# A change to a kernel

A Trainium2 kernel in raw Bass. Each change is traced through the code before it is run; then its result is given, and at the end why.

## The inputs

From the reference program:

~~~python
D_MODEL = 1024
BATCH = 1
SEQ = 256
DEPTH = 2
N_A_LAYERS = DEPTH // 2
N_B_LAYERS = DEPTH - N_A_LAYERS
MIX_W = D_MODEL
MEM_LEN = 256
MEM_HEADS = 4
MEM_HEAD_DIM = 64
MEM_W = MEM_HEADS * MEM_HEAD_DIM
SEQ_MIX_W = MIX_W - MEM_W
HGRN_EXPAND = 128
HGRN_HEADS = SEQ_MIX_W // HGRN_EXPAND
HGRN_DK = HGRN_EXPAND
HGRN_DV = SEQ_MIX_W // HGRN_HEADS
HGRN_CHUNK = 64
SB_HEAD_DIM = 64
SB_HEADS = SEQ_MIX_W // SB_HEAD_DIM
SB_BLOCK = 128
A_IN_W = 4 * SEQ_MIX_W + MEM_W
B_IN_W = SEQ_MIX_W + MEM_W
N_GROUPS = 4
EXPERTS_PER_GROUP = 4
N_EXPERTS = N_GROUPS * EXPERTS_PER_GROUP
TOP_K_IN_GROUP = 2
D_EXPERT = 256
DEEPNORM_ALPHA = (2 * DEPTH) ** 0.25
DEEPNORM_BETA = (8 * DEPTH) ** -0.25
LN_EPS = 1e-5
RMS_EPS = 1e-6
DEPTH_2 = 1
N_MIXERS = 2
N_ATTN_LAYERS = (DEPTH_2 + N_MIXERS - 1) // N_MIXERS
N_SSM_LAYERS = DEPTH_2 // N_MIXERS
ATTN_HEAD_DIM = 64
ATTN_HEADS = D_MODEL // ATTN_HEAD_DIM
Q_BLOCK = 128
SSM_EXPAND = 2
SSM_D_INNER = SSM_EXPAND * D_MODEL
SSM_HEAD_DIM = 64
def setup_inputs(seed=0):
    out = dict(first_inputs(seed))
    for name, value in second_inputs(seed + 1).items():
        if name != "x":
            out[name + "_2"] = value
    return out
def setup_inputs(seed=0):
    import zlib
    import numpy as np
    out = dict(_drawn_inputs(seed))
    spreads = {}
    factors = {'mem': 3.185,
     'a_gnorm': 8.0,
     'w_mem_kv': 3.141,
     'b_group': 8.0,
     'b_router': 8.0,
     'ln_mix_b_2': 2.844,
     'ffn_conv_b_2': 8.0,
     'ln_ffn_b_2': 2.956,
     'ple_b_gate_2': 24.108}
    for name, (base, spread) in spreads.items():
        noise = np.random.default_rng([zlib.crc32(name.encode()), seed]).standard_normal(out[name].shape)
        drawn = base * np.exp(spread * noise) if base else spread * noise
        out[name] = __import__('jax').numpy.asarray(drawn.astype(out[name].dtype))
    for name, factor in factors.items():
        out[name] = (out[name] * factor).astype(out[name].dtype)
    return out
~~~

## The kernel

This version passes the check below. Parts that the changes do not touch are left out, as marked.

~~~python
from contextlib import ExitStack
import concourse.bass as bass
from concourse import mybir
F32 = mybir.dt.float32
F32R = mybir.dt.float32r
I32 = mybir.dt.int32
I8 = mybir.dt.int8
ALU = mybir.AluOpType
ACT = mybir.ActivationFunctionType
AX = mybir.AxisListType.X
P = 128
D = 1024
T = 256
TB = T // P
# ... lines 15 to 21 left out
PAIRS = GROUPS // 2
PER_GROUP = 4
EXPERTS = GROUPS * PER_GROUP
FFN = 2816
FC = FFN // P
ALPHA = 4 ** 0.25
ALPHA_2 = 2 ** 0.25
LN_EPS = 1e-5
RMS_EPS = 1e-6
HG_SCALE = 128 ** -0.5
HD_SCALE = 0.125
NEG = -1e30
HALF = 2048
RING = 4
AHEAD = 3
LEVELS = (64, 32, 16, 8, 4, 2, 1)
STEPS = len(LEVELS) + 2
_sizes = [("A_F", 3), ("A_Q", 3), ("A_IG", 6), ("A_QM", 1), ("MK0", 1), ("MV0", 1),
          ("O0", 4), ("MK1", 1), ("MV1", 1), ("E0", 48), ("B_K", 3), ("B_V", 3), ("B_Q", 3), ("B_QM", 1), ("O1", 4), ("E1", 48),
          ("C_Q", 4), ("C_K", 4), ("C_V", 4), ("O2", 4), ("UP", 22), ("DN", 11), ("PP", 1), ("PG", 4)]
AT = {}
_n = 0
for _name, _k in _sizes:
    AT[_name] = _n
    _n += _k
HALVES = _n
GROUP_ORDER = [("G", 0, 0), ("G", 0, 1), ("G", 1, 0), ("G", 1, 1), ("G", 2, 0), ("G", 2, 1), ("D", 0, 0),
               ("G", 3, 0), ("G", 3, 1), ("D", 1, 0), ("D", 2, 0), ("D", 3, 0)]
G_AT = {0: 0, 1: 2, 2: 4, 3: 7}
D_AT = {0: 6, 1: 9, 2: 10, 3: 11}
PER_G = len(GROUP_ORDER)
UNITS = {}
_order = []
def _unit(name, h, n, banks, who):
    UNITS[name] = (h, n, banks, who)
    _order.append(name)
for _j in range(3):
    _unit(f"A_F{_j}", AT["A_F"] + _j, 1, [_j], "v")
for _j in range(3):
    _unit(f"A_Q{_j}", AT["A_Q"] + _j, 1, [(3 + _j) % 4], "a")
for _j, _w in enumerate("aaa"):
    _unit(f"A_IG{_j}", AT["A_IG"] + 2 * _j, 2, [[2, 3], [0, 1], [2, 3]][_j], _w)
_unit("A_QM", AT["A_QM"], 1, [0], "a")
_unit("MK0", AT["MK0"], 1, [1], "a")
_unit("MV0", AT["MV0"], 1, [2], "a")
_unit("O00", AT["O0"], 2, [0, 1], "v")
_unit("O01", AT["O0"] + 2, 2, [2, 3], "v")
_unit("MK1", AT["MK1"], 1, [4], "a")
_unit("MV1", AT["MV1"], 1, [5], "a")
for _j in range(3):
    _unit(f"B_K{_j}", AT["B_K"] + _j, 1, [_j], "ava"[_j])
_unit("B_V0", AT["B_V"], 2, [0, 1], "av")
_unit("B_V1", AT["B_V"] + 2, 1, [2], "v")
for _j in range(3):
    _unit(f"B_Q{_j}", AT["B_Q"] + _j, 1, [[3, 0, 1][_j]], "ava"[_j])
_unit("B_QM", AT["B_QM"], 1, [2], "v")
_unit("O10", AT["O1"], 2, [0, 1], "v")
_unit("O11", AT["O1"] + 2, 2, [2, 3], "v")
for _j in range(4):
    _unit(f"C_Q{_j}", AT["C_Q"] + _j, 1, [_j], "avav"[_j])
for _j in range(4):
# ... lines 83 to 92 left out
    last = {}
# ... lines 94 to 97 left out
class Tally:
    def __init__(self, eng, sem):
        self.eng, self.sem, self.n, self.dyn = eng, sem, 0, None
# ... lines 101 to 104 left out
    def settle(self, but=0):
# ... lines 106 to 112 left out
    def leave(self, count):
        assert self.n - self.at == self.per, (self.n - self.at, self.per)
        self.n, self.dyn = self.at + self.per * count, None
def build(nc, a, out, FAST_LIMIT=P):
    ctx = ExitStack()
    with ctx:
# ... lines 119 to 121 left out
        def sem(name):
            if name not in sems:
                sems[name] = ctx.enter_context(nc.semaphore(name))
            return sems[name]
        raw = sb("raw", [P, RING, HALF])
# ... lines 127 to 135 left out
        perm = sb("perm", [P, TB, 2 * P], F32R)
        perm_t = sb("perm_t", [P, 2, T], F32R)
# ... lines 138 to 146 left out
        before = sb("before", [P, P])
# ... lines 148 to 172 left out
        slot_gate = sb("slot_gate", [P, 2, 4])
        arena = sb("arena", [P, 9216])
        psum = ctx.enter_context(nc.psum_tensor("psum", [P, 8, 512], F32))
# ... lines 176 to 193 left out
        hi_split = sem("hi_split")
        lo_split = sem("lo_split")
        half_used = sem("half_used")
# ... lines 197 to 205 left out
        def _(sp):
# ... lines 207 to 230 left out
            def experts(layer):
                nonlocal h
                assert h == AT[f"E{layer}"]
# ... lines 234 to 236 left out
                with sp.Fori(0, GROUPS) as g:
                    for n, (kind, j, half) in enumerate(GROUP_ORDER):
                        sp.wait_ge(lo_split, g * PER_G + (h + n - RING + 1))
# ... lines 240 to 248 left out
                h += GROUPS * PER_G
# ... lines 250 to 311 left out
            assert h == HALVES
# ... lines 313 to 322 left out
        def _(pool):
# ... lines 324 to 337 left out
            def keep(tile, op, fill, base, step, mult, n=P):
                own.did(pool.affine_select(out=tile, in_=tile, compare_op=op, fill=fill, base=base,
# ... lines 340 to 348 left out
            own.did(pool.iota(slot_no[:], pattern=[[1, P]], base=0, channel_multiplier=0,
# ... lines 350 to 352 left out
            for i, L in enumerate(LEVELS):
# ... lines 354 to 356 left out
                own.link(pool.affine_select(out=up, in_=up, compare_op=ALU.is_ge, fill=0.0, base=0,
                                            pattern=[[-2 * L, nb], [0, L]], channel_multiplier=1))
                own.link(pool.affine_select(out=up, in_=up, compare_op=ALU.is_ge, fill=0.0, base=L - 1,
# ... lines 360 to 362 left out
            own.link(pool.affine_select(out=dg, in_=dg, compare_op=ALU.is_equal, fill=0.0, base=0,
# ... lines 364 to 399 left out
        c_rows = perm[:].rearrange("p b t -> p (b t)")[:, 0:384]
# ... lines 401 to 406 left out
        A_HALVES = list(range(AT["A_IG"], AT["O0"]))
        N_STEPS = 3 * STEPS
        def decayed(st):
            p, i = divmod(st, STEPS)
            return (STEPS - 1) * p + min(i + 1, STEPS - 1)
        ends = {UNITS[u][0] + UNITS[u][1] - 1: u for u in _order}
        def mem_work(layer, h):
            return (ar(0, 4, 2, T) if layer == 0 else ar(6656, 2, 2, T))[:, h % 4 if layer == 0 else h % 2, :, :]
        B_UNITS = [("S", 0), ("S", 1), ("M", 0), ("S", 2), ("S", 3), ("M", 1), ("S", 4), ("S", 5)]
        C_UNITS = [("F", p) for p in range(8)]
        SLOTS = 4
        def slot(u):
            return 2 * (u % SLOTS)
        r_log = rt[:, 0:40].rearrange("p (b e) -> p b e", b=2)
        r_g = rt[:, 40:48].rearrange("p (b e) -> p b e", b=2)
        r_eq = rt[:, 48:56]
        r_cum = rt[:, 56:64]
        r_og = rt[:, 64:72].rearrange("p (b e) -> p b e", b=2)
        r_t16 = rt[:, 72:104].rearrange("p (b g e) -> p b g e", b=2, g=4)
        r_e = rt[:, 104:112].rearrange("p (b e) -> p b e", b=2)
        r_o1 = rt[:, 112:120].rearrange("p (b e) -> p b e", b=2)
        r_o2 = rt[:, 120:128].rearrange("p (b e) -> p b e", b=2)
        r_m = rt[:, 128:144].rearrange("p (n b) -> p n b", b=2)
        r_g4 = rt[:, 144:152].rearrange("p (b e) -> p b e", b=2)
        r_gate = rt[:, 160:192].rearrange("p (b g e) -> p b g e", b=2, g=4)
        r_pos = rt[:, 192:204].rearrange("p (n g) -> p n g", g=4)
        r_i4 = rt[:, 208:216].rearrange("p (b e) -> p b e", b=2)
# ... lines 434 to 440 stand in the diff
            return psum[:, 6 + c, :].rearrange("p (k t) -> p k t", t=P)
        def slots_x(v):
            return v.rearrange("p b (k t) -> p (b k) t", t=2 * P)
        def small_parts(part):
            both = [(r_w[:, l, :, part, :], small_w[:, l, :].rearrange("p (k e) -> p k e", k=KC)) for l in range(2)]
            return both + [(f_w[:, :, part, :], small_w[:, 2, 0:128].rearrange("p (k e) -> p k e", k=KC))]
        @block.tensor
        def _(pe):
            def mm(o, l, r, start, stop, skip=False):
                return pe.matmul(o, l, r, start=start, stop=stop, skip_group_check=skip)
            def free(name):
                for u in free_waits(name):
                    for who, s in (("a", drained_a), ("v", drained_v)):
                        if who in UNITS[u][3]:
                            pe.wait_ge(s, drained_by(u, who))
            def passes(hi, lo, whi, wlo):
                return ((hi, whi), (hi, wlo), (lo, whi))
            def fm_half(name, xh, xl, s=None):
                h, _, banks, _ = UNITS[name]
                free(name)
                pe.wait_ge(lo_split, h + 1)
                fm_products(h, banks[0], xh, xl, s)
            def fm_products(h, bank, xh, xl, s=None):
                wh, wl = (w_half(h, w).rearrange("p (k n) -> p k n", k=8) for w in (w_hi, w_lo))
                for c in range(2):
                    for k in range(KC):
                        if s is not None and c == 0 and k % 4 == 0:
# ... lines 468 to 472 left out
                last.then_inc(half_used, 1)
            def tm256(name, xh, xl):
# ... lines 475 to 484 left out
                last.then_inc(half_used, 1)
            def tm_half(h, half, banks, xh, xl):
# ... lines 487 to 494 left out
                last.then_inc(half_used, 1)
# ... lines 496 to 536 left out
            def a_step(st):
# ... lines 538 to 547 left out
                for hh in range(2):
                    if i == len(LEVELS):
                        last = mm(bank[:, P * hh:P * hh + P], x[:, hh, 0:P], x[:, hh, P:T], True, True)
                        continue
# ... lines 552 to 614 left out
            def project(layer, s):
# ... lines 616 to 618 left out
                for j in range(2):
                    tm_tile(f"O{layer}{j}", xt_hi, xt_lo, s)
# ... lines 621 to 635 left out
            def start_sums(c):
                for b in range(TB):
                    for i, x in enumerate((mt_hi, mt_lo)):
                        at = D * b + 512 * c
                        mm(psum[:, 2 * c + b, :], ident_r[:], x[:].rearrange("p k t -> p (k t)")[:, at:at + 512],
                           i == 0, False, skip=True)
            def experts(layer):
                s = {n: sem(f"{n}{layer}") for n in MOE_SEMS}
                base = AT[f"E{layer}"]
                zeros_row = zeros_r[:].rearrange("p (o n) -> p o n", o=1).to_broadcast([P, 4, P])
                small_logits(r_w[:, layer, :, :, :], 20, r_both, 6 + 6 * layer)
                pe.wait_ge(drained_v, drained_by(f"O{layer}1", "v"))
                pe.wait_ge(sem("x_rest"), layer + 1)
                start_sums(0)
                pe.wait_ge(sem("group_ready"), layer + 1)
                og = rt[:, 64:72]
                mm(psum[:, 5, 0:4], before[:], og[:, 0:4], True, True)
                mm(psum[:, 5, 4:8], ones[:], og[:, 0:4], True, False)
                mm(psum[:, 5, 4:8], before[:], og[:, 4:8], False, True)
                mm(psum[:, 5, 8:12], ones[:], og[:, 0:4], True, False)
                mm(psum[:, 5, 8:12], ones[:], og[:, 4:8], False, True).then_inc(sem("counted"), 1)
                start_sums(1)
                pe.wait_ge(sem("placed"), layer + 1)
                load = pe.value_load(load_max[0:1, 0:1], min_val=0, max_val=T)
                def gather(i):
                    pe.wait_ge(s["perm_ready"], i + 1)
                    for q in range(2):
# ... lines 663 to 668 stand in the diff
                        for k in range(4 * r, 4 * r + 4):
                            o = psum[:, 4 + k // 2, T * (k % 2):T * (k % 2) + T]
                            n = 0
                            for b in range(TB):
                                for x in (mt_hi, mt_lo):
                                    xv = x[:].rearrange("p k t -> p (k t)")
                                    last = mm(o, xv[:, D * b + P * k:D * b + P * k + P], perm[:, b, :],
# ... lines 676 to 690 stand in the diff
                        pe.wait_ge(s["y_lo"], of_group(i, q, n + 1, 2))
                        for b in range(TB):
                            for y in (xt_hi, xt_lo):
                                mm(psum[:, 2 * n + b, :], perm_t[:, q, P * b:P * b + P],
                                   y[:, 4 * n:4 * n + 4, P * q:P * q + P], False, False, skip=True)
                def group(i, q, dense):
                    nb = TB if dense else 1
                    e0 = 16 * layer
                    def gu_bank(j, b):
                        return 4 + 2 * (j % 2) + b if dense else 4 + j % 2
                    def gate_up(j):
                        if j >= 2:
                            pe.wait_ge(sem("ht_hi_ready"), of_group(i, q, e0 + j - 1, PER_GROUP))
                            pe.wait_ge(sem("ht_lo_ready"), of_group(i, q, e0 + j - 1, PER_GROUP))
                        for half in range(2):
                            if j == 0 and q == 0 and not dense:
                                pe.wait_ge(s["xg_hi"], i * 2 + (half + 1))
                                pe.wait_ge(s["xg_lo"], i * 2 + (half + 1))
                            h = base + G_AT[j] + half
                            pe.wait_ge(lo_split, of_group(i, q, h + 1, PER_G))
                            wh, wl = (w_half(h, w).rearrange("p (k n) -> p k n", k=4) for w in (w_hi, w_lo))
                            for b in range(nb):
                                for kk in range(4):
                                    k = 4 * half + kk
                                    at = P * b if dense else P * q
                                    ts = slice(at, at + P)
                                    for n, (x, w) in enumerate(passes(xt_hi[:, k, ts], xt_lo[:, k, ts],
# ... lines 718 to 720 left out
                            last.then_inc(half_used, 1)
                    def turn_h(j):
                        pe.wait_ge(sem("h_ready"), of_group(i, q, e0 + j + 1, PER_GROUP))
                        for f in range(2):
                            for b in range(nb):
                                last = pe.transpose(
                                    psum[:, gu_bank(j, 0), P * nb * f + P * b:P * nb * f + P * b + P],
                                    ex_h[:, j % 2, b, P * f:P * f + P], ident[:])
                        last.then_inc(sem("h_turned"), 1)
                    def down(j):
                        pe.wait_ge(sem("ht_hi_ready"), of_group(i, q, e0 + j + 1, PER_GROUP))
                        pe.wait_ge(sem("ht_lo_ready"), of_group(i, q, e0 + j + 1, PER_GROUP))
                        h = base + D_AT[j]
                        pe.wait_ge(lo_split, of_group(i, q, h + 1, PER_G))
                        wh, wl = (w_half(h, w).rearrange("p (k n) -> p k n", k=2) for w in (w_hi, w_lo))
                        for c in range(2):
                            for b in range(nb):
                                for f in range(2):
                                    ts = slice(P * b, P * b + P)
                                    for n, (x, w) in enumerate(passes(
                                            ht_hi[:, j % 2, f, ts], ht_lo[:, j % 2, f, ts],
                                            wh[:, f, 512 * c:512 * c + 512], wl[:, f, 512 * c:512 * c + 512])):
                                        if dense:
                                            last = mm(psum[:, 2 * c + b, :], x, w, False, False, skip=True)
                                        else:
                                            last = mm(psum[:, 6 + c, :], x, w, j == 0 and f == 0 and n == 0,
                                                      j == 3 and f == 1 and n == 2)
                            if c == 0 and j == 3 and not dense:
                                last.then_inc(s["y_sum"], 1)
                        last.then_inc(half_used, 1)
# ... lines 751 to 756 stand in the diff
                    turn_h(1)
                    down(0)
                    gate_up(3)
                    turn_h(2)
                    down(1)
                    turn_h(3)
                    down(2)
                    down(3)
                    if q and not dense:
                        scatter(i, 1)
                with pe.If(load < FAST_LIMIT + 1):
                    with pe.Fori(0, PAIRS) as i:
                        gather(i)
                        for q in range(2):
                            group(i, q, False)
                with pe.Else():
                    with pe.Fori(0, PAIRS) as i:
                        for q in range(2):
                            group(i, q, True)
                for q in range(4):
                    last = mm(psum[:, q, :], zeros_r[:], zeros_row, False, True, skip=True)
                last.then_inc(sem("moe_done"), 1)
            project(0, 4)
            fm_half("MK1", mt_hi, mt_lo)
            tm256("MV1", mt_hi, mt_lo)
            pe.wait_ge(drained_a, drained_by("MV1", "a"))
            turn_normed(6, 0)
# ... lines 784 to 914 left out
            with pe.Fori(0, FC // 4) as i:
                for j in range(2):
                    pe.wait_ge(sem("ff_free"), i * 2 + (j + 1))
                    up_pair(j, AT["UP"] + 2 * j, i)
            pe.wait_ge(sem("ff_free"), 11)
            up_pair(0, AT["UP"] + 20)
            def row_half(h, xh, xl, bank, first, last_one):
# ... lines 922 to 932 left out
                last.then_inc(half_used, 1)
# ... lines 934 to 958 left out
        def _(act):
            own = Tally(act, sem("act_own"))
            done = [0]
            def fn(o, i, f, **kw):
                return act.activation(o, i, f, **kw)
            def round_to(upto):
                while done[0] < min(upto, HALVES):
                    h = done[0]
                    act.wait_ge(raw_in[h % RING], 32 * (h // RING + 1))
                    if h >= RING:
                        act.wait_ge(half_used, h - RING + 1)
                    fn(w_half(h, w_hi), w_half(h, raw), ACT.Copy).then_inc(hi_split, 1)
                    done[0] += 1
            def used(h):
                round_to(h + 1 + AHEAD)
                act.wait_ge(half_used, h + 1)
            def split_set(s, n=4):
                act.wait_ge(tr_done, s + 1)
                dst, c0 = (mt_hi, 4 * (s - 2)) if s in (2, 3) else (mt_hi, 6) if s == 20 else (xt_hi, 4 * (s % 2))
                fn(dst[:, c0:c0 + n, :].rearrange("p k t -> p (k t)"),
                   psum[:, 4 + 2 * (s % 2):4 + 2 * (s % 2) + n // 2, :].rearrange("p b n -> p (b n)"), ACT.Copy)\
                    .then_inc(tr_hi, 1)
            def copy_unit(name, dst, bank, scale=1.0, f=ACT.Copy):
                used(UNITS[name][0] + UNITS[name][1] - 1)
# ... lines 983 to 995 left out
            for v, w in small_parts(0):
                last = fn(v, w, ACT.Copy)
# ... lines 998 to 1000 left out
            for j in range(3):
                used(AT["A_F"] + j)
# ... lines 1003 to 1014 left out
            def a_drain(name):
                if name == "A_IG0":
                    used(UNITS[name][0] + 1)
                    for b in range(TB):
                        last = fn(mixed[:, b, 0:512], psum[:, UNITS[name][2][b], :], ACT.Copy)
                    last.then_inc(drained_a, 1)
                elif name == "A_IG1":
                    used(UNITS[name][0] + 1)
                    for b in range(TB):
                        bank = psum[:, UNITS[name][2][b], :]
                        fn(mixed[:, b, 512:768], bank[:, 0:256], ACT.Copy)
                        last = fn(hg[:, b, 0:256], bank[:, 256:512], ACT.Silu)
                    last.then_inc(drained_a, 1)
                elif name == "A_IG2":
                    used(UNITS[name][0] + 1)
# ... lines 1030 to 1042 left out
            for n, h in enumerate(A_HALVES):
# ... lines 1044 to 1047 left out
                round_to(h + AHEAD)
# ... lines 1049 to 1057 left out
                              bias=peak[:, c:c + 1], accum_out=total[:, c:c + 1])
                last.then_inc(sem("mem_prob"), 1)
            def mem_pt(layer, h, bank):
                act.wait_ge(sem("mem_turned"), 4 * layer + h + 1)
                fn(mem_work(layer, h).rearrange("p m t -> p (m t)"), psum[:, bank, :], ACT.Copy)\
                    .then_inc(sem("mem_pt"), 1)
            for h in range(4):
                mem_exp(0, h, 4 + h)
            for p in range(3):
                act.wait_ge(sem("hg_out"), p + 1)
                fn(sq[:, p, :], psum[:, p, :], ACT.Square).then_inc(sem("squared"), 1)
            for h in range(4):
                mem_pt(0, h, 4 + h)
            def experts(layer):
                base, e0 = AT[f"E{layer}"], 16 * layer
                s = {n: sem(f"{n}{layer}") for n in MOE_SEMS}
                act.wait_ge(ln_done, 4 * layer + 2)
                fn(mt_hi[:].rearrange("p k t -> p (k t)"), x_res[:].rearrange("p b d -> p (b d)"), ACT.Copy)\
                    .then_inc(sem("x_rounded"), 1)
                act.wait_ge(sem("logits_t"), layer + 1)
                fn(logits_t[0:40, :], psum[0:40, 4, 0:T], ACT.Copy).then_inc(sem("logits_copied"), 1)
                act.wait_ge(sem("group_log"), layer + 1)
                fn(rt[:, 40:48], rt[:, 40:48], ACT.Exp).then_inc(sem("group_exp"), 1)
                act.wait_ge(sem("expert_log"), layer + 1)
                fn(rt[:, 104:112], rt[:, 104:112], ACT.Exp).then_inc(sem("expert_exp"), 1)
                act.preload_act_table_set("silu_and_others")
                round_to(base + 3)
# ... lines 1085 to 1100 stand in the diff
                    def rnd(upto):
                        while mark[0] < upto:
                            h = base + mark[0]
                            act.wait_ge(raw_in[h % RING],
                                        of_group(i, q, 32 * (h // RING + 1), 32 * PER_G // RING))
                            act.wait_ge(half_used, of_group(i, q, h - RING + 1, PER_G))
                            fn(w_half(h, w_hi), w_half(h, raw), ACT.Copy).then_inc(hi_split, 1)
                            mark[0] += 1
                    def used_g(n):
                        rnd(n + 1 + AHEAD)
                        act.wait_ge(half_used, of_group(i, q, base + n + 1, PER_G))
                    def gu_bank(j, b):
                        return 4 + 2 * (j % 2) + b if dense else 4 + j % 2
                    def silu(j):
                        used_g(G_AT[j] + 1)
                        if j >= 2:
                            act.wait_ge(sem("h_ready"), of_group(i, q, e0 + j - 1, PER_GROUP))
                        for b in range(nb):
                            last = fn(ex_s[:, j % 2, b, :], psum[:, gu_bank(j, b), 0:256], ACT.Silu)
                        last.then_inc(sem("silu_ready"), 1)
                    def h_round(j):
                        act.wait_ge(sem("h_turned"), of_group(i, q, e0 + j + 1, PER_GROUP))
                        if j >= 2:
                            act.wait_ge(half_used, of_group(i, q, base + D_AT[j - 2] + 1, PER_G))
                        fn(ht_hi[:, j % 2, :, 0:P * nb],
                           psum[:, gu_bank(j, 0), 0:2 * P * nb].rearrange("p (f t) -> p f t", f=2), ACT.Copy)\
                            .then_inc(sem("ht_hi_ready"), 1)
# ... lines 1128 to 1136 left out
                    rnd(PER_G + 2)
                    if not dense:
                        for c in range(2):
                            if c:
                                act.wait_ge(half_used, of_group(i, q, base + 12, PER_G))
                            else:
                                act.wait_ge(s["y_sum"], of_group(i, q, 1, 1))
                            fn(xt_hi[:, 4 * c:4 * c + 4, P * q:P * q + P], y_tile(c), ACT.Copy)\
                                .then_inc(s["y_hi"], 1)
                    rnd(PER_G + 3)
# ... lines 1147 to 1155 left out
                done[0] += GROUPS * PER_G
# ... lines 1157 to 1172 left out
            round_to(AT["B_QM"] + 1 + AHEAD)
# ... lines 1174 to 1222 left out
            fn(c_rows[:, 0:P], psum[:, 6, 0:P], ACT.Copy)
            fn(c_rows[:, P:384], psum[:, 6, 0:T], ACT.Copy).then_inc(sem("c_split"), 1)
# ... lines 1225 to 1237 left out
            def fox_pt(p):
# ... lines 1239 to 1241 left out
                fn(c_pt[:, p % 2, :, :], psum[:, slot(p):slot(p) + 2, 0:384], ACT.Copy).then_inc(sem("fox_pt"), 1)
# ... lines 1243 to 1245 left out
            round_to(AT["UP"] + 3)
            split_set(18)
            split_set(19)
            def ff_pair(j, i=None):
                h = AT["UP"] + 2 * j
                def at(n, per):
                    return n if i is None else i * per + n
                if i is None:
                    used(h)
                else:
                    for hh in (h + 3, ):
                        act.wait_ge(raw_in[hh % RING], at(32 * (hh // RING + 1), 32))
                        act.wait_ge(half_used, at(hh - RING + 1, 4))
                        fn(w_half(hh, w_hi), w_half(hh, raw), ACT.Copy).then_inc(hi_split, 1)
                    act.wait_ge(half_used, at(h + 1, 4))
                for c in range(2):
                    k = 2 * j + c
                    w2, bb = ((conv[:, t, k:k + 1] if i is None else conv[:, t, bass.ds(i * 4 + k, 1)])
# ... lines 1264 to 1267 left out
                if i is None:
                    used(h + 1)
                else:
                    hh = h + 4
                    act.wait_ge(raw_in[hh % RING], at(32 * (hh // RING + 1), 32))
                    act.wait_ge(half_used, at(hh - RING + 1, 4))
                    fn(w_half(hh, w_hi), w_half(hh, raw), ACT.Copy).then_inc(hi_split, 1)
# ... lines 1275 to 1282 left out
            def row_round(j):
                if j >= 4:
                    act.wait_ge(half_used, AT["DN"] + j - 3)
                q = 2 * (j % 4)
                fn(mt_hi[:, q:q + 2, :].rearrange("p k t -> p (k t)"), ff_a[:, 2 * j:2 * j + 2, :]
                   .rearrange("p k t -> p (k t)"), ACT.Copy).then_inc(sem("fa_hi"), 1)
# ... lines 1289 to 1297 left out
            act.wait_ge(half_used, AT["PP"])
            split_set(20, n=2)
            for r in range(4):
                act.wait_ge(sem("last_turned"), r + 1)
                fn(xt_hi[:, 2 * r:2 * r + 2, :].rearrange("p k t -> p (k t)"), psum[:, r % 2, :], ACT.Copy)\
                    .then_inc(sem("last_hi"), 1)
            for j in range(2):
                for b in range(TB):
                    n = 2 * j + b
                    if b == 0:
                        round_to(AT["PG"] + 2 * j + 2 + AHEAD)
# ... lines 1309 to 1311 left out
        def _(dve):
# ... lines 1313 to 1318 left out
            def split_to(upto):
                while done[0] < min(upto, HALVES):
                    h = done[0]
                    if h >= RING:
                        dve.wait_ge(half_used, h - RING + 1)
                    split_half(h, h + 1)
                    done[0] += 1
            def used(h):
                split_to(h + 1 + AHEAD)
                dve.wait_ge(half_used, h + 1)
# ... lines 1329 to 1342 left out
            def copy_unit(name, dst, bank, scale=None):
                used(UNITS[name][0] + UNITS[name][1] - 1)
# ... lines 1345 to 1358 left out
            split_to(3)
# ... lines 1360 to 1369 left out
            for j in range(3):
                used(AT["A_F"] + j)
# ... lines 1372 to 1380 left out
            for j in range(3):
                split_to(AT["A_Q"] + j + 1 + AHEAD)
# ... lines 1383 to 1448 left out
            for n, h in enumerate(A_HALVES):
# ... lines 1450 to 1459 left out
                if h < A_HALVES[-1]:
                    split_to(h + AHEAD)
# ... lines 1462 to 1479 left out
            split_to(AT["O0"] + AHEAD)
# ... lines 1481 to 1506 left out
            def norm(n, alpha, ready, whole=False):
# ... lines 1508 to 1532 left out
                if whole:
                    ready(0)
# ... lines 1535 to 1541 left out
                    gather_stats(1)
                    shift(0)
                    scale(1)
                    shift(1)
                    return
                ready(0)
                add(0, 0)
                add(1, 0)
                own.settle(1)
                measure(0, 0)
                own.settle(1)
                measure(1, 0)
                if n % 2 == 0:
                    dve.nop().then_inc(drained_v, 1)
                ready(1)
                add(0, 1)
                own.settle()
                measure(0, 1)
                add(1, 1)
                own.settle(1)
                gather_stats(0)
                measure(1, 1)
                own.settle()
                if n % 2 == 0:
                    dve.nop().then_inc(drained_v, 1)
                gather_stats(1)
                dve.wait_ge(gain_in, 32 * (n + 1))
                for b in range(TB):
                    scale(b)
                    shift(b)
            def projected(layer):
                return lambda c: used(AT[f"O{layer}"] + 2 * c + 1)
            def summed(ready, value):
                return lambda c: dve.wait_ge(ready, value)
            def first_of(o, x, m):
                own.link(dve.tensor_tensor(r_eq.rearrange("p (b e) -> p b e", b=2), x,
                                           m.rearrange("p (b o) -> p b o", o=1).to_broadcast([P, 2, 4]), ALU.is_equal))
                own.link(dve.tensor_tensor_scan(r_cum, reset4[:], r_eq, 0.0, ALU.mult, ALU.add))
                own.link(dve.scalar_tensor_tensor(o.rearrange("p b e -> p (b e)"), r_cum, 1.0, r_eq,
                                                  ALU.is_equal, ALU.mult))
            def wide(v):
                return v.rearrange("p (b o) -> p b o", o=1).to_broadcast([P, 2, 4])
            def place(layer, pair):
                for b in range(TB):
                    for q in range(2):
                        g = bass.ds(pair * 2 + q, 1) if not isinstance(pair, int) else slice(2 * pair + q, 2 * pair + q + 1)
                        last = dve.tensor_scalar(perm[:, b, P * q:P * q + P], slot_no[:], r_pos[:, b, g], r_og[:, b, g],
                                                 ALU.is_equal, ALU.mult)
                last.then_inc(sem(f"perm_ready{layer}"), 1)
            def route(layer):
                dve.wait_ge(sem("x_rounded"), layer + 1)
                rest(mt_lo[:].rearrange("p k t -> p (k t)"), x_res[:].rearrange("p b d -> p (b d)"),
                     mt_hi[:].rearrange("p k t -> p (k t)")).then_inc(sem("x_rest"), 1)
                dve.wait_ge(sem("logits"), layer + 1)
                dve.wait_ge(small_in, 80)
                own.link(dve.tensor_tensor(r_log, psum[:, 4, 0:40].rearrange("p (b e) -> p b e", b=2),
                                           r_bias[:, layer, :].rearrange("p (o e) -> p o e", o=1)
                                           .to_broadcast([P, 2, 20]), ALU.add))
                own.link(dve.tensor_reduce(r_m[:, 0, :], r_log[:, :, 0:4], AX, ALU.max))
                dve.tensor_tensor(r_g, r_log[:, :, 0:4], wide(r_m[:, 0, :]), ALU.subtract)\
                    .then_inc(sem("group_log"), 1)
                first_of(r_og, r_log[:, :, 0:4], r_m[:, 0, :])
                dve.nop().then_inc(sem("group_ready"), 1)
# ... lines 1605 to 1608 left out
                dve.nop().then_inc(sem("placed"), 1)
                place(layer, 0)
                own.link(dve.tensor_tensor(
                    r_t16, r_log[:, :, 4:20].rearrange("p b (g e) -> p b g e", g=4),
                    r_og.rearrange("p b (g o) -> p b g o", o=1).to_broadcast([P, 2, 4, 4]), ALU.mult))
                own.link(dve.tensor_reduce(r_i4, r_t16.rearrange("p b g e -> p b e g"), AX, ALU.add))
                own.link(dve.tensor_reduce(r_m[:, 4, :], r_i4, AX, ALU.max))
                dve.tensor_tensor(r_e, r_i4, wide(r_m[:, 4, :]), ALU.subtract).then_inc(sem("expert_log"), 1)
                first_of(r_o1, r_i4, r_m[:, 4, :])
                dve.wait_ge(sem("group_exp"), layer + 1)
                own.link(dve.tensor_reduce(r_m[:, 2, :], r_g, AX, ALU.add))
                own.link(dve.reciprocal(r_m[:, 3, :], r_m[:, 2, :]))
                dve.wait_ge(sem("expert_exp"), layer + 1)
                own.link(dve.scalar_tensor_tensor(r_e2, r_o1, -2.0, r_e, ALU.mult, ALU.add))
                own.link(dve.tensor_reduce(r_m[:, 6, :], r_e2, AX, ALU.max))
                first_of(r_o2, r_e2, r_m[:, 6, :])
                own.link(dve.tensor_scalar(r_m[:, 7, :], r_m[:, 6, :], 1.0, None, ALU.add))
                own.link(dve.reciprocal(r_m[:, 7, :], r_m[:, 7, :]))
                own.did(dve.scalar_tensor_tensor(r_m[:, 7, :], r_m[:, 7, :], 1.0 / ALPHA, r_m[:, 3, :],
                                                 ALU.mult, ALU.mult))
                own.link(dve.tensor_tensor(r_o1, r_o1, r_o2, ALU.add))
                own.link(dve.tensor_tensor(r_g4, r_e, r_o1, ALU.mult))
                own.link(dve.tensor_tensor(r_g4, r_g4, wide(r_m[:, 7, :]), ALU.mult))
                own.link(dve.tensor_tensor(
                    r_gate, r_g4.rearrange("p b (o e) -> p b o e", o=1).to_broadcast([P, 2, 4, 4]),
                    r_og.rearrange("p b (g o) -> p b g o", o=1).to_broadcast([P, 2, 4, 4]), ALU.mult))
                dve.nop().then_inc(sem("gated"), 1)
# ... lines 1636 to 1642 stand in the diff
                        dve.wait_ge(s["xg_hi"], i * 2 + (r + 1))
                        rest(xt_lo[:, 4 * r:4 * r + 4, :], slots_x(psum[:, 4 + 2 * r:6 + 2 * r, :]),
# ... lines 1645 to 1651 stand in the diff
                            dve.wait_ge(half_used, of_group(i, q, h - RING + 1, PER_G))
                            split_half(h, of_group(i, q, h + 1, PER_G))
                            mark[0] += 1
                    def used_g(n):
                        spl(n + 1 + AHEAD)
                        dve.wait_ge(half_used, of_group(i, q, base + n + 1, PER_G))
                    def gu_bank(j, b):
                        return 4 + 2 * (j % 2) + b if dense else 4 + j % 2
                    def hidden(j):
                        used_g(G_AT[j] + 1)
                        dve.wait_ge(sem("silu_ready"), of_group(i, q, e0 + j + 1, PER_GROUP))
                        if j >= 2:
                            dve.wait_ge(sem("h_turned"), of_group(i, q, e0 + j - 1, PER_GROUP))
                        for b in range(nb):
                            gate = (r_gate[:, b, bass.ds(i * 2 + q, 1), j:j + 1].rearrange("p a e -> p (a e)")
                                    if dense else slot_gate[:, q, j:j + 1])
                            last = dve.scalar_tensor_tensor(ex_h[:, j % 2, b, :], psum[:, gu_bank(j, b), 256:512],
                                                            gate, ex_s[:, j % 2, b, :], ALU.mult, ALU.mult)
                        last.then_inc(sem("h_ready"), 1)
                    def h_rest(j):
                        dve.wait_ge(sem("ht_hi_ready"), of_group(i, q, e0 + j + 1, PER_GROUP))
                        rest(ht_lo[:, j % 2, :, 0:P * nb],
                             psum[:, gu_bank(j, 0), 0:2 * P * nb].rearrange("p (f t) -> p f t", f=2),
                             ht_hi[:, j % 2, :, 0:P * nb]).then_inc(sem("ht_lo_ready"), 1)
                    hidden(0)
                    hidden(1)
                    h_rest(0)
                    hidden(2)
                    h_rest(1)
                    hidden(3)
                    if q and not dense:
                        place(layer, PAIRS - 1 - i)
                    h_rest(2)
                    spl(12)
                    h_rest(3)
                    spl(PER_G + 2)
                    if not dense:
                        for c in range(2):
# ... lines 1690 to 1696 stand in the diff
                        for q in range(2):
                            group(i, q, False)
                with dve.Else():
                    with dve.Fori(0, PAIRS) as i:
                        for q in range(2):
                            group(i, q, True)
                done[0] += GROUPS * PER_G
            split_set(4)
            split_set(5)
            norm(0, ALPHA, projected(0))
            split_set(6)
            split_set(7)
            route(0)
            experts(0)
            norm(1, ALPHA, summed(sem("moe_done"), 1), whole=True)
            split_set(8)
            split_set(9)
            copy_unit("B_K1", pair(b_k, 1), 1)
            copy_unit("B_V0", mixed[:, 1, 0:512], 1)
            used(UNITS["B_V1"][0])
            dve.tensor_copy(mixed[:, :, 512:768], psum[:, 2, :].rearrange("p (b n) -> p b n", b=2))\
                .then_inc(drained_v, 1)
            copy_unit("B_Q1", pair(b_q, 1), 0, HD_SCALE)
            copy_unit("B_QM", b_qm[:].rearrange("p c t -> p (c t)"), 2, HD_SCALE)
            def maxima(u):
                kind, p = B_UNITS[u]
                if kind == "M":
# ... lines 1724 to 1827 left out
            split_to(AT["UP"] + 3)
            def ff_pair(j, i=None):
                h = AT["UP"] + 2 * j
                def at(n, per):
                    return n if i is None else i * per + n
                if i is None:
                    split_to(h + 1 + AHEAD)
                else:
                    hh = h + 3
                    dve.wait_ge(half_used, at(hh - RING + 1, 4))
                    split_half(hh, at(hh + 1, 4))
                dve.wait_ge(sem("ff_mid"), at(j + 1, 2))
                for lag, tap in ((1, 1), (2, 0)):
                    for c in range(2):
                        k = 2 * j + c
                        w = conv[:, tap, k:k + 1] if i is None else conv[:, tap, bass.ds(i * 4 + k, 1)]
# ... lines 1844 to 1851 left out
                if i is None:
                    split_to(h + 2 + AHEAD)
                    dve.wait_ge(half_used, h + 2)
                else:
                    hh = h + 4
                    dve.wait_ge(half_used, at(hh - RING + 1, 4))
                    split_half(hh, at(hh + 1, 4))
                    dve.wait_ge(half_used, at(h + 2, 4))
                dve.wait_ge(sem("ff_gelu"), at(j + 1, 2))
                fa = ff_a[:, 2 * j:2 * j + 2, :] if i is None else ff_a[:, bass.ds(i * 4 + 2 * j, 2), :]
# ... lines 1862 to 1882 left out
            for j in range(FC // 2):
                split_to(AT["DN"] + j + 4)
# ... lines 1885 to 1887 left out
            split_to(AT["PP"] + 1)
            norm(5, ALPHA_2, summed(half_used, AT["DN"] + 11))
# ... lines 1890 to 1894 left out
            for j in range(2):
                used(AT["PG"] + 2 * j + 1)
# ... lines 1897 to 1937 left out
~~~

## The check

Each version is built for the chip and then run in the instruction-level simulator with its race detector on. The run must end, and the outputs must be finite and agree with the reference within bounds. A version can fail by a data race, a semaphore race, a deadlock, NaN or inf, wrong values, a read of memory that it has not written, or a refusal by the build. The simulator fills memory that was never written with NaN and refuses most reads of bytes that still belong to an earlier tile.

## Change 1, to the kernel above

~~~diff
--- before.py
+++ after.py
@@ -434,7 +434,7 @@
         r_e2 = rt[:, 216:224].rearrange("p (b e) -> p b e", b=2)
         r_mx = rt[:, 224:225]
         MOE_SEMS = ("perm_ready", "turned_perm", "perm_out", "gathered", "xg_hi", "xg_lo", "y_sum", "y_hi",
-                    "y_lo")
+                    "y_lo", "slot_gates", "gates_out")
         def of_group(i, q, n, per):
             return i * (2 * per) + (q * per + n)
         def y_tile(c):
@@ -663,6 +663,7 @@
                         for b in range(TB):
                             last = pe.transpose(psum[:, 6, T * q + P * b:T * q + P * b + P],
                                                 perm[:, b, P * q:P * q + P].bitcast(F32), ident[:])
+                    last.then_inc(s["turned_perm"], 1)
                     for r in range(2):
                         if r:
                             pe.wait_ge(s["perm_out"], i + 1)
@@ -676,15 +677,15 @@
                                               n == 0, n == 3)
                                     n += 1
                         last.then_inc(s["gathered"], 1)
-                        if r:
-                            continue
-                        pe.wait_ge(sem("gated"), layer + 1)
-                        for q in range(2):
-                            for b in range(TB):
-                                last = mm(psum[:, 7, 4 * q:4 * q + 4], perm[:, b, P * q:P * q + P].bitcast(F32),
-                                          r_gate[:, b, bass.ds(i * 2 + q, 1), :].rearrange("p a e -> p (a e)"),
-                                          b == 0, b == 1)
-                        last.then_inc(s["turned_perm"], 1)
+                    pe.wait_ge(sem("gated"), layer + 1)
+                    pe.wait_ge(s["xg_hi"], i * 2 + 1)
+                    pe.wait_ge(s["xg_lo"], i * 2 + 1)
+                    for q in range(2):
+                        for b in range(TB):
+                            last = mm(psum[:, 5, 4 * q:4 * q + 4], perm[:, b, P * q:P * q + P].bitcast(F32),
+                                      r_gate[:, b, bass.ds(i * 2 + q, 1), :].rearrange("p a e -> p (a e)"),
+                                      b == 0, b == 1)
+                    last.then_inc(s["slot_gates"], 1)
                 def scatter(i, q):
                     for n in range(2):
                         pe.wait_ge(s["y_hi"], of_group(i, q, n + 1, 2))
@@ -751,6 +752,8 @@
                     gate_up(0)
                     if q and not dense:
                         scatter(i, 0)
+                    if q == 0 and not dense:
+                        pe.wait_ge(s["gates_out"], i + 1)
                     gate_up(1)
                     turn_h(0)
                     gate_up(2)
@@ -1085,16 +1088,15 @@
                 act.wait_ge(sem("placed"), layer + 1)
                 load = act.value_load(load_max[0:1, 0:1], min_val=0, max_val=T)
                 def gather(i):
+                    act.wait_ge(s["turned_perm"], i + 1)
+                    fn(perm_t[:].rearrange("p q t -> p (q t)"), psum[:, 6, :], ACT.Copy).then_inc(s["perm_out"], 1)
                     for r in range(2):
                         act.wait_ge(s["gathered"], i * 2 + (r + 1))
                         fn(xt_hi[:, 4 * r:4 * r + 4, :], slots_x(psum[:, 4 + 2 * r:6 + 2 * r, :]), ACT.Copy)\
                             .then_inc(s["xg_hi"], 1)
-                        if r:
-                            continue
-                        act.wait_ge(s["turned_perm"], i + 1)
-                        fn(slot_gate[:].rearrange("p q e -> p (q e)"), psum[:, 7, 0:8], ACT.Copy)
-                        fn(perm_t[:].rearrange("p q t -> p (q t)"), psum[:, 6, :], ACT.Copy)\
-                            .then_inc(s["perm_out"], 1)
+                    act.wait_ge(s["slot_gates"], i + 1)
+                    fn(slot_gate[:].rearrange("p q e -> p (q e)"), psum[:, 5, 0:8], ACT.Copy)\
+                        .then_inc(s["gates_out"], 1)
                 def group(i, q, dense):
                     nb = TB if dense else 1
                     mark = [3]
@@ -1636,7 +1638,7 @@
             def experts(layer):
                 base, e0 = AT[f"E{layer}"], 16 * layer
                 s = {n: sem(f"{n}{layer}") for n in MOE_SEMS}
-                split_to(base + 3)
+                split_to(base + 1)
                 load = dve.value_load(load_max[0:1, 0:1], min_val=0, max_val=T)
                 def gather(i):
                     for r in range(2):
@@ -1645,7 +1647,7 @@
                              xt_hi[:, 4 * r:4 * r + 4, :]).then_inc(s["xg_lo"], 1)
                 def group(i, q, dense):
                     nb = TB if dense else 1
-                    mark = [3]
+                    mark = [3 if q else 1]
                     def spl(upto):
                         while mark[0] < upto:
                             h = base + mark[0]
@@ -1690,7 +1692,7 @@
                             dve.wait_ge(s["y_hi"], of_group(i, q, c + 1, 2))
                             rest(xt_lo[:, 4 * c:4 * c + 4, P * q:P * q + P], y_tile(c),
                                  xt_hi[:, 4 * c:4 * c + 4, P * q:P * q + P]).then_inc(s["y_lo"], 1)
-                    spl(PER_G + 3)
+                    spl(PER_G + (1 if q else 3))
                 with dve.If(load < FAST_LIMIT + 1):
                     with dve.Fori(0, PAIRS) as i:
                         gather(i)
~~~

### Trace

1. The diff, hunk by hunk.
 - MOE_SEMS gains `slot_gates` and `gates_out`, one of each per layer.
 - PE gather: `turned_perm` now fires after the transposes into bank 6. The gate matmuls move from bank 7 to bank 5 and come after both gather halves, with waits on `gated`, `xg_hi` and `xg_lo`.
 - PE group: for q=0 on the fast path, a wait on `gates_out` precedes `gate_up(1)`.
 - ACT gather: `perm_t` is copied first, and `slot_gate` last, from bank 5.
 - DVE experts: `split_to(base + 3)` becomes `split_to(base + 1)`.
 - DVE group: `mark` starts at `3 if q else 1`.
 - DVE group end: `spl(PER_G + 3)` becomes `spl(PER_G + (1 if q else 3))`.

2. Could bank 6 be overwritten before `perm_t` is copied? The r=1 matmuls write banks 6 and 7 after `pe.wait_ge(s["perm_out"], i + 1)`. ACT posts it from the copy, after `turned_perm` >= i+1. There is one increment per trip: 1 at i=0, 2 at i=1. The previous trip's scatter(i,1) reads `perm_t` on PE ahead of the new transposes, and the Trainium skill states that matmuls complete in program order. Closed.

3. Could bank 5 collide? Gather r=0 fills bank 4 (k=0,1) and bank 5 (k=2,3). The gate matmuls wait for `xg_hi` and `xg_lo` >= 2i+1, so both readers of r=0 are finished. `gate_up(0)` for q=0 writes bank 4 only, because `gu_bank` gives 4 + j%2. `gate_up(1)` writes bank 5 after `gates_out` >= i+1, posted by the bank 5 copy. The start at q=1 clears written-bits of a q=0 sum that is already complete and keeps its data. Closed.

4. Is `slot_gate` written before DVE reads it? `hidden(0)` waits for `silu_ready`. ACT issues that silu after the `slot_gate` copy on a strict FIFO queue. The next overwrite, at i+1, follows scatter(i,1), whose y values depend on every `hidden` of the group. `perm` is rewritten by `place` in group (i,1), after `hidden(3)`, and PE is past the gate matmuls by then. Closed.

5. Could the fast path hang at the new waits? ACT's r=0 and r=1 copies need only `gathered`. DVE's `xg_lo` needs DVE to have left `route`, which posts `gated` earlier. PE's `gated` wait sits after all gathers, and ACT's final copy needs only `slot_gates`. No cycle.

6. The half numbers from `_sizes`: A_F 0, A_Q 3, A_IG 6, A_QM 12, MK0 13, MV0 14, O0 15, MK1 19, MV1 20, E0 21, B_K 69, B_V 72, B_Q 75, B_QM 78, O1 79, E1 83, C_Q 131.

7. Layer 0 split marks. `projected(0)` calls `used(15 + 2c + 1)`, and at c=1 this is `split_to(18 + 1 + 3)` = 22 = base + 1. So `split_to(base + 1)` finds done = 22. Group (0,0) starts with mark 1, half 22, which is the next unsplit half. `hidden(0)` runs spl(5): n=1,2,3 need `half_used` up to 21, and n=4 needs 22, which PE posts after half 21. The wait for 23 needs half 22, split at n=1. The q=0 group ends at n=14, q=1 starts at 3 and ends at n=12, and the next pair starts at n=1. At the end, halves below 21+49=70 are split, and done = 22+48 = 70. Layer 0 is consistent.

8. Does the same starting mark hold for layer 1? There are no MK1/MV1 halves between O1 and E1. `projected(1)` at c=1 calls `used(79 + 3)`, hence `split_to(82 + 1 + 3)` = 86. That is base + 3, since base = 83. The call to norm with `projected(1)` is in left-out lines, but `projected` takes a layer, PE waits for `drained_by(f"O{layer}1", "v")`, and norm posts those drains for even n. Nothing but such a call fits unit O11.

9. So on entry to experts(1), done = 86 and `lo_split` = 86. `split_to(base + 1)` = `split_to(84)` has nothing to do and does not take done back. Group (0,0) nevertheless sets mark 1, and `spl(5)` runs `split_half(84, ...)` and `split_half(85, ...)` a second time. This holds on both the fast and the dense branch, because `mark` ignores `dense`.

10. What may the other engines have done by then? SP loads half h once `lo_split` >= h - 3. With `lo_split` = 86, half 88 (needs 85) and half 89 (needs 86) are released into raw slots 0 and 1, the slots of halves 84 and 85. The body of `split_half` is left out; its waits are h+1 and its role is the remainder of raw minus w_hi into w_lo, as `rest` does elsewhere. The repeated split of 84 waits for `half_used` >= 81 and a count for half 84 only, both long met. So DVE reads raw slot 0 while the DMA of half 88 may be writing it, and no wait relates the two.

11. The same repetition on the PE side: `gate_up(0)` half 1 waits for `lo_split` >= 85, already met by the first split. PE reads w_lo slot 0 for half 84 while DVE rewrites that slot. DVE's wait for `half_used` >= 85 comes only after spl(5). Nothing orders this pair either. The Trainium skill says the engines run in parallel and order only through semaphores.

12. Later effects. Layer 1 adds 14 + 10 + 14 + 10 = 48 increments, so `lo_split` reaches 134 and done becomes 86+48 = 134. The halves really split stop below 83+49 = 132. Halves 132 and 133 (C_Q) get no low part of their own, and the counts run two ahead from the first repeat, so PE may also take low parts too early. Wrong values would follow, but the counts still add up and no hang is needed.

13. Forecast: the bank moves hold and layer 0 is exact. Layer 1 starts two halves further ahead than the new mark assumes. The first fault met is the unordered repeated split of halves 84 and 85 against the raw DMA and PE's reads, which should be reported as a data race ahead of any output comparison.

Verdict before the run: it fails with a data race (chance of passing: 4 in 100).

### Result

The version failed with a data race.

~~~text
RaceCondition: Single-core race (core 0)
READ(raw) without proper synchronization with prior op WRITE(raw) that updates raw_in2 to 400, but this READ only waited on raw_in2 >= 384. The prior op is SDMA packets on HWDGE queue of SP (qSPDynamicHW) engines 0,1,2,3,4,5,6,7,8,9,10,11,12,13,14,15 (#104 on engine 0).
Prior Instruction I-175 :  SP DMACopy out=[dt.float32@raw_set+4096:[[8192, 128], [512, 4], [1, 256]], R64[SP_bcreg0_lo:SP_bcreg0_hi]] in=[dt.float32@in_w_gate_set:R[SP_tmp_173][[256, 128], [32768, 4], [1, 256]], R64[SP_bcreg0_lo:SP_bcreg0_hi]] queue=qSPDynamicHW mode=Copy oob_is_err=True cce_op=AluOpType.bypass single_packet=False ant_dge_precooked=True  update:S[raw_in2]+=16
Current Instruction I-9129 : DVE TensorTensor wait:S[hi_split]>=R[DVE_tmp_9126] out=[dt.float32r@w_lo_set+4096:[[8192, 128], [1, 2048]]] in=[dt.float32@raw_set+4096:[[8192, 128], [1, 2048]], dt.float32@w_hi_set+4096:[[8192, 128], [1, 2048]]] op=AluOpType.subtract  update:S[lo_split]++1
~~~

## Trying a fix

Step 7 missed this layer 0 fault. `raw_in2` at 384 completes half 46; 400 is reached by the first DMA of half 50, same slot. The DVE subtract waits only for `hi_split` itself; 384 is the reported ordering. In a q=1 group the untouched `spl(PER_G + 2)` reaches mark 14, so n=12 and 13 (halves 45, 46) are split and the new `spl(PER_G + 1)` does nothing. The next pair restarts at the new mark 1: 21+24+1 = 46 is split again. The first split took `lo_split` to 47, which releases half 50 on SP. Repair must make every starting mark equal the halves already split. Capping the earlier call does so for layer 0; reading the offset from `done` also mends layer 1's repeat of 84 and 85 (steps 8 and 9).

~~~diff
--- before.py
+++ after.py
@@ -1640,4 +1640,5 @@
                 s = {n: sem(f"{n}{layer}") for n in MOE_SEMS}
                 split_to(base + 1)
+                first = done[0] - base
                 load = dve.value_load(load_max[0:1, 0:1], min_val=0, max_val=T)
                 def gather(i):
@@ -1648,5 +1649,5 @@
                 def group(i, q, dense):
                     nb = TB if dense else 1
-                    mark = [3 if q else 1]
+                    mark = [3 if q else first]
                     def spl(upto):
                         while mark[0] < upto:
@@ -1687,5 +1688,5 @@
                     spl(12)
                     h_rest(3)
-                    spl(PER_G + 2)
+                    spl(PER_G + (min(first, 2) if q else 2))
                     if not dense:
                         for c in range(2):
@@ -1693,5 +1694,5 @@
                             rest(xt_lo[:, 4 * c:4 * c + 4, P * q:P * q + P], y_tile(c),
                                  xt_hi[:, 4 * c:4 * c + 4, P * q:P * q + P]).then_inc(s["y_lo"], 1)
-                    spl(PER_G + (1 if q else 3))
+                    spl(PER_G + (first if q else 3))
                 with dve.If(load < FAST_LIMIT + 1):
                     with dve.Fori(0, PAIRS) as i:
~~~

With offset 1, layer 0 runs marks 1 to 15, then 3 to 13, ending at 70. With offset 3, layer 1 runs 3 to 15 twice, ending at 134. Every half is split once, and both branches agree. In layer 0, half n=1 of the next pair is split in `hidden(0)` before any wait on PE's use of it, so no cycle appears. The remaining risk is a left-out reader or a later fault in the bank 5 move; both look small. Chance of passing: 88 in 100.

The patched version passed the check.

The run confirms that the message is gone and the check passes; the patched version was not run on a chip. The patch cures the fault by matching start and end marks. In layer 0's q=1 groups it gives up the split of n=13 before the y drain, and layer 1 keeps the old marks, so nothing is deferred there. The offset of 3 rests on the left-out `norm` call that uses `projected(1)`. No hunk was tested alone.

## Why change 1 failed

The deciding rule is the code's own: each half is split once, because its `lo_split` count lets SP refill its raw slot. Before the change, entry at base + 3, a start at 3 and an end at PER_G + 3 agreed, and the unchanged call asked for less than that end. The Trainium skill says engines order only through semaphores, so a chip can compute a low part from overwritten raw data.

The trace in hindsight. The forecast of a data race was right, but it rested on another instance: step 9's layer 1 repeat of halves 84 and 85, not the reported layer 0 repeat of 46. Step 13's "The first fault met" is therefore false.

Step 7, "q=1 starts at 3 and ends at n=12": it ends at n=13, so "Layer 0 is consistent" and step 13's "layer 0 is exact" are false. Layer 0's splits reach half 70, not only those "below 21+49=70".

Steps 9 and 10, "`lo_split` = 86": repeats of 46 and 70 make it 88, which also releases halves 90 and 91.

Step 12, "14 + 10 + 14 + 10 = 48": 14+11+14+11 = 50, giving 138 rather than "134"; half 132 is split, leaving only 133. Since done is 134, "the counts still add up" is false as well. Its "two ahead from the first repeat" is false too: `lo_split` is one ahead after the repeat of 46, two after that of 70, and four after those of 84 and 85.

The layer 1 repeat follows from the code but its race was not run; the patched version lacks it, since done = 86 = base + 3 makes `first` 3. Steps 8 and 10 leaned on left-out lines; the message confirms the `hi_split` wait.

To carry over. When the starting mark of a split-ahead loop changes, run every `spl` call in the body, unchanged ones included, and check that the final mark less PER_G equals the next group's start. Check also that the progress on entry matches that start in each layer.
